# A change to a kernel

A Trainium2 kernel in raw Bass. Each change is traced through the code before it is run; then its result is given, and at the end why.

## The inputs

From the reference program:

~~~python
D_MODEL = 1024
BATCH = 1
SEQ = 512
DEPTH = 2
RET_HEADS = 4
RET_QK_DIM = D_MODEL // RET_HEADS
RET_V_DIM = 2 * RET_QK_DIM
RET_QK_W = RET_HEADS * RET_QK_DIM
RET_V_W = RET_HEADS * RET_V_DIM
RET_CHUNK = 128
ROPE_BASE = 10000.0
SB_HEADS = 16
SB_DIM = 64
SB_W = SB_HEADS * SB_DIM
SB_BLOCK = 128
D_FF = 4 * D_MODEL
N_MOD = 6
EPS = 1e-6
GN_EPS = 1e-5
IN_SPLITS = (RET_QK_W, RET_QK_W, RET_V_W, RET_V_W, SB_W, SB_W, SB_W, D_MODEL, D_MODEL)
IN_W = sum(IN_SPLITS)
kernel_name = "hybrid_retention_stickbreaking_gated_block"
_drawn_inputs = setup_inputs
def setup_inputs(seed: int = 0) -> dict:
    key = jax.random.key(seed)
    ks = jax.random.split(key, 16)
    f32 = jnp.float32
    def w(k, shape, fan_in):
        return jax.random.normal(k, shape, f32) * (fan_in ** -0.5)
    def gain(k, shape):
        return 1.0 + 0.02 * jax.random.normal(k, shape, f32)
    return {
        "x": jax.random.normal(ks[0], (BATCH, SEQ, D_MODEL), f32),
        "c": jax.random.normal(ks[1], (BATCH, D_MODEL), f32),
        "norm_mix_g": gain(ks[2], (DEPTH, D_MODEL)),
        "w_in": w(ks[3], (DEPTH, D_MODEL, IN_W), D_MODEL),
        "w_ret_out": w(ks[4], (DEPTH, RET_V_W, D_MODEL), RET_V_W),
        "w_sb_out": w(ks[5], (DEPTH, SB_W, D_MODEL), SB_W),
        "w_mix_out": w(ks[6], (DEPTH, D_MODEL, D_MODEL), D_MODEL),
        "norm_mlp_g": gain(ks[7], (DEPTH, D_MODEL)),
        "w_up": w(ks[8], (DEPTH, D_MODEL, D_FF), D_MODEL),
        "w_down": w(ks[9], (DEPTH, D_FF, D_MODEL), D_FF),
        "w_ada": w(ks[10], (DEPTH, D_MODEL, N_MOD * D_MODEL), D_MODEL),
        "b_ada": 0.02 * jax.random.normal(ks[11], (DEPTH, N_MOD * D_MODEL), f32),
        "final_g": gain(ks[12], (D_MODEL,)),
    }
def setup_inputs(seed=0):
    import zlib
    import numpy as np
    out = dict(_drawn_inputs(seed))
    spreads = {}
    factors = {'norm_mix_g': 3.283, 'norm_mlp_g': 2.876, 'final_g': 2.878}
    for name, (base, spread) in spreads.items():
        noise = np.random.default_rng([zlib.crc32(name.encode()), seed]).standard_normal(out[name].shape)
        drawn = base * np.exp(spread * noise) if base else spread * noise
        out[name] = __import__('jax').numpy.asarray(drawn.astype(out[name].dtype))
    for name, factor in factors.items():
        out[name] = (out[name] * factor).astype(out[name].dtype)
    return out
~~~

## The kernel

This version passes the check below. Parts that the changes do not touch are left out, as marked.

~~~python
import math
from contextlib import ExitStack
import numpy as np
import concourse.bass as bass
from concourse import mybir
P = 128
D = 1024
SEQ = 512
DEPTH = 2
KT = D // P
TB = SEQ // P
UNIT = 256
# ... lines 13 to 16 left out
D_FF = 4096
QUARTERS = D_FF // D
MODS = 6
SHIFT1, SCALE1, GATE1, SHIFT2, SCALE2, GATE2 = range(MODS)
# ... lines 21 to 30 left out
MIX = SB_OUT + 4
MLP = MIX + 4
# ... lines 33 to 62 left out
PAIRS = KT // 2
T1, T2, T3, T4 = range(4)
DOWN = 4
SEVEN_UNITS = ([8 * f + m for f in range(1, QUARTERS) for m in range(DOWN)]
               + [8 * f + DOWN + d for f in range(QUARTERS - 1) for d in (1, 2, 3)])
# ... lines 68 to 70 left out
def is_seven(unit):
    return unit - MLP in SEVEN_RANK
def seven(layer, f, j):
    return SEVENS * layer + SEVEN_RANK[8 * f + j]
def plain(pair, unit):
    layer, at = divmod(2 * pair + unit, LAYER_UNITS)
    return layer * (LAYER_UNITS - SEVENS) + sum(not is_seven(n) for n in range(at))
def low_order(layer):
    order, pair = [], layer * LAYER_PAIRS
# ... lines 80 to 95 left out
def hybrid_trunk(nc, x, c, norm_mix_g, w_in, w_ret_out, w_sb_out, w_mix_out, norm_mlp_g,
# ... lines 97 to 102 left out
    with ctx:
# ... lines 104 to 111 left out
        y_hi = sb("y_hi", [P, KT, SEQ], f32r)
        y_lo = sb("y_lo", [P, KT, SEQ], f32r)
        first_y = nc.alloc_sbuf_tensor_at("first_y", [P, 2, KT, SEQ], f32, offset=y_base)
        ya_base = nc.sbuf_base
        ya = sb("ya", [P, KT, SEQ])
# ... lines 117 to 130 left out
        t_hi = nc.alloc_sbuf_tensor_at("t_hi", [P, 4, PAIRS, HALF], f32r, offset=slab_base)
        t_lo = nc.alloc_sbuf_tensor_at("t_lo", [P, 4, PAIRS, HALF], f32r, offset=work_base + 4 * 2048)
        wx_hi, wx_lo = (nc.alloc_sbuf_tensor_at(name, [P, 3, PAIRS, P], f32r, offset=ya_base + 4 * 3 * PAIRS * P * i)
                        for i, name in enumerate(("wx_hi", "wx_lo")))
        tu_hi = [h_hi[:, 0:KT:2, HALF:SEQ], h_lo[:, 0:KT:2, HALF:SEQ],
                 nc.alloc_sbuf_tensor_at("tu_hi3", [P, PAIRS, HALF], f32r, offset=slab_base + 4 * 4 * PAIRS * HALF)[:, :, :],
                 nc.alloc_sbuf_tensor_at("tu_hi4", [P, PAIRS, HALF], f32r, offset=work_base + 4 * 1024)[:, :, :]]
        tu_lo = [nc.alloc_sbuf_tensor_at(f"tu_lo{i + 1}", [P, PAIRS, HALF], f32r, offset=at)[:, :, :]
                 for i, at in enumerate([work_base + 4 * (6144 + PAIRS * HALF * n) for n in range(3)]
                                        + [ya_base + 4 * 2 * 3 * PAIRS * P])]
# ... lines 141 to 143 left out
        before = sb("before", [P, P + 1])
# ... lines 145 to 172 left out
        x_tok = ya[:, :, :].rearrange("p a b -> p (a b)").rearrange("p (t d) -> p t d", t=TB)
        qk = part(0, 4, SEQ)
        qk_hi = y_hi[:, 4:8, :]
        v_lo = y_lo[:, 4:8, :]
        g_ret = part(4096, TB, SEQ)
        p_ret = part(P_AT, CAUSAL)
        p_hi = y_hi[:, 4:8, :].rearrange("p a b -> p (a b)")[:, 0:CAUSAL]
# ... lines 180 to 191 left out
        causal_t, carry_t = slab[:, 0:CAUSAL], slab[:, CAUSAL:2 * CAUSAL]
        logits = slab[:, 2 * CAUSAL:4 * CAUSAL].rearrange("p (a n) -> p a n", a=2)
        gate_t = part(8704, SEQ)
        sg = part(0, KT, SEQ)
        merged_t = part(4096, 2, SEQ)
        relu_t = part(0, 2, SEQ)
        u_t = part(1024, 2, SEQ)
        y_T = part(2048, KT, SEQ)
# ... lines 200 to 205 stand in the diff
            return w_raw[:, s, :, :].rearrange("p k n -> p (k n)").rearrange("p (i q n) -> p q i n", i=PAIRS, q=4)
        A11, A21, A12, A22 = range(4)
        proj = ctx.enter_context(nc.psum_tensor("proj", [P, 2, SEQ], f32))
        att = ctx.enter_context(nc.psum_tensor("att", [P, 6, SEQ], f32))
        att_flat = att[:, :, :].rearrange("p b n -> p (b n)")
        at_layer = (part(6144, 2, SEQ), part(7168, SEQ))
        at_mlp = (part(0, 2, SEQ), part(1024, SEQ))
        TAIL_BANKS = (4, 5)
# ... lines 214 to 218 left out
        def sums_24(j):
            return (proj[:, :, :] if 1 <= j < DOWN else att[:, 4:6, :]).rearrange("p a (i n) -> p a i n", i=PAIRS)
# ... lines 221 to 263 left out
        bank_free = [sem("bank_free0"), sem("bank_free1")]
# ... lines 265 to 279 left out
        u_ready, u_half, u_split = sem("u_ready"), sem("u_half"), sem("u_split")
# ... lines 281 to 284 left out
        b12_copied, tu_made, tu_half, tu_ready = sem("b12_copied"), sem("tu_made"), sem("tu_half"), sem("tu_ready")
# ... lines 286 to 364 left out
        def _(pool):
# ... lines 366 to 383 left out
            pool.memset(ya[:, :, :], 0.0).then_inc(ya_cleared, 1)
# ... lines 385 to 424 left out
        def _(act):
# ... lines 426 to 433 left out
            def square(n, k, buffers):
                if k >= 2:
                    act.wait_ge(sq_used, SUMMED[n] + max(2, k - 1))
                act.activation(buffers[0][:, k % 2, :], x_T[:, k, :], ACT.Square).then_inc(squared, 1 if k < 6 else 2)
            def square_half(n, k, t, buffers):
                act.wait_ge(sq_used, SUMMED[n] + k - 1)
                act.activation(buffers[0][:, k % 2, HALVES[t]], x_T[:, k, HALVES[t]], ACT.Square).then_inc(squared, 1)
            for k in range(KT):
                if k % 2:
                    act.wait_ge(x_turned, k + 1)
                    act.activation(x_T[:, k, :], att[:, k % 6, :], ACT.Copy).then_inc(x_ready, 1)
# ... lines 445 to 456 left out
            def split_half(pair, unit, j, kh):
# ... lines 458 to 460 left out
                act.activation(w_hi[:, 2 * s + j, ks, :], w_raw[:, s, ks, P * j:P * (j + 1)],
                               ACT.Copy).then_inc(hi_ready, 1)
            def seven_split(layer, f, j, which):
                s, slot = j % 2, 2 * (j % 2)
                q = seven(layer, f, j)
                if which == 0:
                    act.wait_ge(raw_in[s], 16 * (layer * LAYER_PAIRS + 4 * f + (MLP + j) // 2 + 1))
# ... lines 468 to 480 left out
            def products(pair, unit, j):
                act.wait_ge(proj_done, 2 * plain(pair, unit) + j + 1)
            def added(pair, unit, half):
                act.wait_ge(bank_free[half], plain(pair, unit) + 2)
# ... lines 485 to 489 left out
            def copy_rows(i):
                act.wait_ge(rows_done, i + 1)
                cols = P * FIRST_PIECES[i][2]
                act.activation(row_sum[:, i % 2, 0:cols], att[:, 4 + i % 2, 0:cols], ACT.Copy).then_inc(rows_copied, 1)
# ... lines 494 to 539 left out
            def square_part(n, k, t, buffers):
                added_before = 3 * t + k - 2 if k >= 6 else k - 2
                act.wait_ge(sq_used, SUMMED[n] + 1 + added_before)
                act.activation(buffers[0][:, k % 2, HALVES[t]], x_T[:, k, HALVES[t]], ACT.Square).then_inc(squared, 1)
# ... lines 544 to 576 left out
            def copy_ada(layer, i, batch):
                act.wait_ge(ada_added, 6 * layer + 3 * i + batch + 1)
                act.activation(ada_rows[:, :], att[:, ADA_BANK, 0:UNIT], ACT.Copy).then_inc(ada_copied, 1)
# ... lines 580 to 583 left out
            for layer in range(DEPTH):
# ... lines 585 to 604 left out
                for i in range(RET_LOOPS):
                    pair = first + RET_PAIRS * i
                    for j in range(2):
# ... lines 608 to 624 left out
                        for n in range(2):
                            act.wait_ge(qk_rotated, 2 * head + n + 1)
                            act.activation(qk_hi[:, 2 * n:2 * n + 2, :], qk[:, 2 * n:2 * n + 2, :],
                                           ACT.Copy).then_inc(qk_half, 1)
# ... lines 629 to 634 left out
                        for t in (2, 3, 0, 1):
                            act.activation(v_hi[:, t, :], v_of(t), ACT.Copy).then_inc(v_half, 1)
                        for half in range(2):
                            split_weights(pair, u + 5, half)
                        for n, j in enumerate((0, 1, 3, 2)):
                            act.wait_ge(probs_made, 4 * head + n + 1)
                            act.activation(p_hi[:, OFF[j]:OFF[j] + WID[j]], p_ret[:, OFF[j]:OFF[j] + WID[j]],
                                           ACT.Copy).then_inc(probs_half, 1)
# ... lines 643 to 661 left out
                def store_k(pair, unit, half):
                    products(pair, unit, half)
                    act.activation(k_hi[:, half, :], proj[:, half, :], ACT.Copy).then_inc(k_half, 1)
# ... lines 665 to 669 left out
                def store_v(pair, unit, half, to=v_next):
                    products(pair, unit, half)
                    act.activation(to[:, 2 * half:2 * half + 2, :],
                                   proj[:, half, :].rearrange("p (a n) -> p a n", a=2),
                                   ACT.Copy).then_inc(bank_free[half], 1)
# ... lines 675 to 687 left out
                def head_pair_out(n, tile):
                    act.wait_ge(sb_done, n + 1)
                    act.activation(y_hi[:, tile, :], att[:, SB_OUT_BANK:SB_OUT_BANK + 1, :], ACT.Copy).then_inc(sb_half, 1)
# ... lines 691 to 702 left out
                def group(pair, g, at, last):
                    n = 8 * layer + 2 * g
                    logs(n)
                    for half in range(2):
                        act.wait_ge(gate_used, 8 * layer + 2 * g + half + 1)
                        products(pair, at, half)
                        act.activation(gate_t, proj[:, half, :], ACT.Sigmoid).then_inc(bank_free[half], 1)
# ... lines 710 to 715 left out
                    if last:
                        for half in range(2):
                            gate(pair, at + 1, half, sg[:, half, :], bank_free[half])
# ... lines 719 to 728 left out
                    if last:
                        products(pair, at + 2, 0)
                        act.activation(sg[:, 2, :], proj[:, 0, :], ACT.Sigmoid).then_inc(bank_free[0], 1)
                        split_weights(pair, at + 4, 0)
                        products(pair, at + 2, 1)
                        act.activation(sg[:, 3, :], proj[:, 1, :], ACT.Sigmoid).then_inc(bank_free[1], 1)
# ... lines 735 to 738 left out
                        gate(pair, at + 3, 0, sg[:, 4, :], bank_free[0])
                        gate(pair, at + 3, 1, sg[:, 5, :], bank_free[1])
# ... lines 741 to 753 left out
                for half in range(2):
                    gate(first, GB_LAST, half, sg[:, 6 + half, :], bank_free[half])
                for m in range(4):
                    for half in range(2):
                        act.wait_ge(merged_sum, KT * layer + 2 * m + half + 1)
                        act.activation(h_hi[:, 2 * m + half, :], merged_t[:, half, :], ACT.Copy).then_inc(merged_half, 1)
# ... lines 760 to 767 left out
                def split_t(which):
                    act.wait_ge(t_made, 4 * layer + which + 1)
                    act.activation(t_hi[:, which, :, :], t_sum[:, which, :, :], ACT.Copy).then_inc(t_half, 1)
                def split_tu(f, which):
                    n = (QUARTERS - 1) * layer + f
                    act.wait_ge(tu_made, 4 * PAIRS * n + 4 * (PAIRS - 1) + which + 1)
                    act.activation(tu_hi[which], tu_sum[which], ACT.Copy).then_inc(tu_half, 1)
                def high_u(f, k):
                    act.wait_ge(u_ready, KT * (4 * layer + f) + k + 1)
                    if k % 2 == 0 and f < QUARTERS - 1:
                        act.activation(tu_sum[T3][:, k // 2, :], u_bank(0)[:, HALF:SEQ], ACT.Copy).then_inc(b12_copied, 1)
                    act.activation(y_hi[:, k, :], u_bank(k), ACT.Copy).then_inc(u_half, 1)
                def relu_second(q):
                    act.wait_ge(made[4], q + 1)
                    act.wait_ge(joined_22, q + 1)
                    act.activation(relu_t[:, 1, :], att[:, q % 2, :], ACT.Relu).then_inc(u_relued, 1)
                def seven_unit(pair, f, j):
                    q, up = seven(layer, f, j), j < DOWN
                    after_up, after_seven = 1 <= j < DOWN, j != DOWN + 1
                    def ahead(which):
                        if is_seven(MLP + 8 * f + j + 1):
                            seven_split(layer, f + (j + 1) // 8, (j + 1) % 8, which)
                        elif which in (0, 4):
                            split_weights(pair, MLP + j + 1, which // 4)
                    if after_seven:
                        act.wait_ge(made[7], q)
                    else:
                        products(pair, MLP + DOWN, 1)
                    ahead(0)
                    if after_up:
                        high_u(f, 2 * j - 2)
                    act.wait_ge(made[1], q + 1)
# ... lines 800 to 810 stand in the diff
                    elif after_seven:
                        act.wait_ge(made[4], q)
                    ahead(4)
                    act.wait_ge(made[6], q + 1)
                    if q > 0:
                        act.wait_ge(joined_12, q)
                    act.activation(relu_t[:, 0, HALF:SEQ], chain_bank(q), ACT.Copy).then_inc(sixth_copied, 1)
                    if after_up:
                        high_u(f, 2 * j - 1)
                    act.wait_ge(made[3], q + 1)
                    ahead(3)
                    if up:
                        act.wait_ge(joined_11, q + 1)
                        act.wait_ge(joined_12, q + 1)
                        act.activation(relu_t[:, 0, :], FIRST_TILE, ACT.Relu).then_inc(u_relued, 1)
                def up(pair, f):
                    for m in range(DOWN):
                        if f > 0:
                            seven_unit(pair, f, m)
                            continue
                        for half in range(2):
# ... lines 832 to 839 stand in the diff
                                split_t(2 * (m - 2) + half)
                def down(pair, f):
                    q = seven(layer, f, DOWN + 1)
                    if f > 0:
                        high_u(f, KT - 2)
                        act.wait_ge(made[7], q)
                        seven_split(layer, f, DOWN + 1, 0)
                        relu_second(q - 1)
# ... lines 848 to 853 stand in the diff
                    split_tu(f, T2)
                    seven_split(layer, f, DOWN + 1, 3)
                    split_tu(f, T3)
                    split_tu(f, T4)
                    for d in (1, 2, 3):
                        seven_unit(pair, f, DOWN + d)
                def last_down(pair, f):
                    q = seven(layer, f, DOWN - 1)
                    high_u(f, KT - 2)
                    act.wait_ge(made[7], q + 1)
                    split_weights(pair, MLP + DOWN + 1, 0)
                    relu_second(q)
                    high_u(f, KT - 1)
                    split_weights(pair, MLP + DOWN + 1, 1)
                    if layer < DEPTH - 1:
                        products(pair, MLP + DOWN, 0)
                        act.dma_start(rope_t, rope).then_inc(rope_in, 16)
                    for m in range(2 if layer < DEPTH - 1 else 3):
                        for half in range(2):
                            products(pair, MLP + DOWN + m, half)
                            if m < 2:
                                split_weights(pair, MLP + DOWN + m + 2, half)
                            added(pair, MLP + DOWN + m, half)
                            square(2 * layer + 2, 2 * m + half, at_layer)
                    if layer < DEPTH - 1:
                        norm_tail(2 * layer + 2, pair, MLP + 6, at_layer)
                    else:
                        final_tail(2 * DEPTH, pair, MLP + 7, at_layer)
                for f in range(QUARTERS - 1):
                    up(first + 4 * f, f)
                    down(first + 4 * f, f)
                up(first + 4 * (QUARTERS - 1), QUARTERS - 1)
                last_down(first + 4 * (QUARTERS - 1), QUARTERS - 1)
# ... lines 887 to 890 left out
        def _(pe):
# ... lines 892 to 931 left out
            def first_products(ks, js=(0, 1)):
                for j in js:
                    if ks[0] == 0:
                        pe.wait_ge(lo_ready, 2 * (j + 1) + LO_CREDIT)
                        pe.wait_ge(bank_free[j], 1)
# ... lines 937 to 989 left out
            def half_unit(pair, unit, j, hi, lo, tile_ready=None, between=None, between_at=KT // 2):
# ... lines 991 to 993 left out
                pe.wait_ge(bank_free[j], plain(pair, unit) + 1)
# ... lines 995 to 1006 left out
            def first_unit(pair, unit, hi, lo, tile_ready, steps, used=None, first_bank=None):
                k0 = 0
                for step in steps:
                    for j in range(2):
                        slot = 2 * (unit % 2) + j
                        if k0 == 0:
                            pe.wait_ge(lo_ready, 8 * pair + 4 * unit + 2 * (j + 1) + LO_CREDIT)
                            if j == 1 or first_bank is None:
                                pe.wait_ge(bank_free[j], plain(pair, unit) + 1)
# ... lines 1016 to 1026 left out
            def v_units(pair, unit):
                for kh in range(2):
                    pe.wait_ge(lo_ready, 8 * pair + 4 * (unit + 1) + 2 * (kh + 1) + LO_CREDIT)
                    for k in range(KH * kh, KH * (kh + 1)):
                        for t in range(TB):
                            if k == 0 and t in (0, 3):
                                pe.wait_ge(bank_free[t // 2], plain(pair, unit) + 1)
# ... lines 1034 to 1041 left out
            def token_unit(pair, unit):
                slot = 2 * (unit % 2)
                pe.wait_ge(lo_ready, 8 * pair + 4 * unit + 4 + LO_CREDIT)
                for t in range(TB):
                    if t % 2 == 0:
                        pe.wait_ge(bank_free[t // 2], plain(pair, unit) + 1)
# ... lines 1048 to 1060 left out
            def tail_units(n, pair, unit, hi, lo, buffers):
                for t in range(2):
                    for m in range(2):
                        for j in range(2):
# ... lines 1065 to 1067 left out
                            if m == 0:
                                pe.wait_ge(bank_free[j], plain(pair, unit) + 1 + t)
# ... lines 1070 to 1099 left out
            def turn_first_tokens(pair, unit):
                pe.wait_ge(x_normed, NORM_STEPS * 2 * DEPTH + KT)
                for t in range(2):
                    for k in range(KT):
                        if t == 0 and k % 4 == 0:
                            pe.wait_ge(bank_free[k // 4], plain(pair, unit) + 2)
# ... lines 1106 to 1108 left out
            def final_unit(pair, unit, hi, lo, buffers):
                for t in range(2):
                    for j in range(2):
# ... lines 1112 to 1114 left out
                        if t == 0:
                            pe.wait_ge(lo_ready, 8 * pair + 4 * unit + 2 * (j + 1) + LO_CREDIT)
                            pe.wait_ge(bank_free[j], plain(pair, unit) + 1)
# ... lines 1118 to 1125 left out
            def normed_unit(n, pair, unit, buffers):
                for t in range(2):
                    k0 = 0
                    for step in (1, 1, 1, 1, 1, 1, 1, 1) if t == 0 else (1, 1, 1, 1, 4):
                        for j in range(2):
                            slot = 2 * (unit % 2) + j
                            if t == k0 == 0:
                                pe.wait_ge(lo_ready, 8 * pair + 4 * unit + 2 * (j + 1) + LO_CREDIT)
                                pe.wait_ge(bank_free[j], plain(pair, unit) + 1)
# ... lines 1135 to 1145 left out
            for layer in range(DEPTH):
                first = layer * LAYER_PAIRS
                for i in range(RET_LOOPS):
                    pair = first + RET_PAIRS * i
                    for h in range(2):
# ... lines 1151 to 1173 left out
                        pe.wait_ge(bank_free[1], plain(pair, u + 4) + 1)
# ... lines 1175 to 1203 left out
                def scores(n, g, tile):
                    q_pair, q_unit = (first + 2 * (g - 1), SB_LOOP + 3) if g else (first, SB_FIRST + 2)
                    pe.wait_ge(bank_free[tile], plain(q_pair, q_unit) + 2)
# ... lines 1207 to 1288 left out
                def tile_read(f, j, tile):
                    if j < DOWN:
                        pe.wait_ge(u_ready, KT * (4 * layer + f) + 2 * j + tile + 1)
                    else:
                        pe.wait_ge(x_added, 2 * (DOWN_SEVENS * layer + DOWN_RANK[8 * f + j]) + tile + 1)
                def wait_t(f, j, which):
                    if j == DOWN + 1:
                        pe.wait_ge(tu_ready, 4 * ((QUARTERS - 1) * layer + f) + which + 1)
                    elif f == 1 and j == 0:
                        pe.wait_ge(t_ready, 4 * layer + which + 1)
                def fourth(pair, f, j):
                    q, s = seven(layer, f, j), j % 2
                    wait_t(f, j, T4)
                    pe.wait_ge(lo_ready, 8 * pair + 4 * (MLP + j) + 4 + LO_CREDIT)
                    pe.wait_ge(joined_22, q + 1)
                    half_product(4, wide, in_slot(2 * s + 1, 1), t_block(j < DOWN, T4), chain_bank(q), False, True)
                def seven_unit(pair, f, j):
                    q, s, up = seven(layer, f, j), j % 2, j < DOWN
                    pe.wait_ge(seven_lo, 3 * q + 1)
                    if j >= 2 and j != DOWN + 1 and j != DOWN + 2:
                        tile_read(f, j - 2, 1)
                    elif j == 0:
                        tile_read(f - 1, DOWN + 2, 1)
                    elif j == 1:
                        tile_read(f - 1, DOWN + 3, 1)
                    elif f > 0:
                        tile_read(f, j - 3, 1)
                    half_product(1, wide, in_slot(2 * s, 0), block_of(up, 0, 0), chain_bank(q), True, False)
                    wait_t(f, j, T1)
                    pe.wait_ge(seven_lo, 3 * q + 3)
                    if q > 0:
                        pe.wait_ge(joined_12, q)
                    half_product(5, wx, in_extra(0), t_block(up, T1), FIFTH, True, False)
                    if j == 0:
                        fourth(pair - 4, f - 1, DOWN + 3)
                    elif j != DOWN + 1:
                        fourth(pair, f, j - 1)
                    wait_t(f, j, T2)
                    pe.wait_ge(sums_lo, q + 1)
                    pe.wait_ge(first_copied, q + 1)
                    half_product(6, wx, in_extra(1), t_block(up, T2), chain_bank(q), False, False)
                    pe.wait_ge(fifth_copied, q + 1)
                    half_product(3, wx, in_extra(2), block_of(up, 1, 1), FIFTH, False, True)
                    if j == 0:
                        tile_read(f - 1, DOWN + 3, 0)
                    elif j != DOWN + 1:
                        tile_read(f, j - 1, 0)
                    elif f > 0:
                        tile_read(f, DOWN - 1, 0)
                    half_product(2, wide, in_slot(2 * s, 1), block_of(up, 1, 0), FIRST_TILE[:, 0:HALF], True, True)
                    wait_t(f, j, T3)
                    pe.wait_ge(sixth_copied, q + 1)
                    half_product(7, wide, in_slot(2 * s + 1, 0), t_block(up, T3), chain_bank(q), False, False)
                def quarter(pair, f):
# ... lines 1343 to 1349 left out
                    for m in range(4 if f < QUARTERS - 1 else 2 if layer < DEPTH - 1 else 3):
# ... lines 1351 to 1353 left out
                        for half in range(2):
                            begins = m == half == 0
                            half_unit(pair, MLP + DOWN + m, half, y_hi, y_lo,
                                      (lambda k: pe.wait_ge(u_split, KT * (4 * layer + f) + k + 1)) if begins else None,
# ... lines 1358 to 1378 left out
        def _(dve):
# ... lines 1380 to 1383 left out
            for s in range(2):
                dve.sem_inc(bank_free[s], 1)
# ... lines 1386 to 1394 left out
            dve.tensor_tensor(c_act[:, :], c_act[:, :], vecs[:, 0, :], ALU.mult).then_inc(c_ready, 1)
# ... lines 1396 to 1438 left out
            def first_scale(k):
# ... lines 1440 to 1443 left out
                dve.scalar_tensor_tensor(att[:, 2 + k % 2, :], x_T[:, k, :], n_scale[:, k:k + 1], att[:, 0, :],
                                         ALU.mult, ALU.mult).then_inc(x_normed, 2)
            def first_low(k):
                dve.wait_ge(h_half, 2 * (k + 1))
                dve.scalar_tensor_tensor(h_lo[:, k, :], att[:, 2 + k % 2, :], n_shift[:, k:k + 1], h_hi[:, k, :],
                                         ALU.add, ALU.subtract).then_inc(h_ready, 2)
            def first_rooted(k):
                dve.tensor_tensor(x_rooted[:, k - 4, :], x_T[:, k, :], att[:, 0, :], ALU.mult).then_inc(x_normed, 2)
# ... lines 1452 to 1456 left out
            def first_rest(k):
                own.settle()
                dve.wait_ge(h_half, 2 * (k + 1))
                dve.tensor_tensor(h_lo[:, k, :], att[:, 2 + k % 2, :], h_hi[:, k, :], ALU.subtract).then_inc(h_ready, 2)
# ... lines 1461 to 1498 left out
            def products(pair, unit, half):
                dve.wait_ge(proj_done, 2 * plain(pair, unit) + half + 1)
            def taken(pair, unit, half):
                dve.wait_ge(bank_free[half], plain(pair, unit) + 2)
            def free(ins, half):
                ins.then_inc(bank_free[half], 1)
            def add_to_x(pair, unit, half, k, gate_col):
                products(pair, unit, half)
                free(dve.scalar_tensor_tensor(x_T[:, k, :], proj[:, half, :], mod[:, ds(gate_col + k, 1)],
                                              x_T[:, k, :], ALU.mult, ALU.add), half)
            def add_tail(n, j, t, pair, unit, gate_col):
# ... lines 1510 to 1513 left out
                else:
                    products(pair, unit, j)
                    dve.scalar_tensor_tensor(x, tail_late(j), gate, x, ALU.mult, ALU.add).then_inc(tail_added, 1)
            def scale_step(n, g):
# ... lines 1518 to 1522 left out
                dve.scalar_tensor_tensor(scaled(g), x_T[:, k, HALVES[t]], n_scale[:, ds(KT * n + k, 1)],
                                         rstd_of(t), ALU.mult, ALU.mult).then_inc(x_normed, 1)
            def low_step(n, g):
                k, t = g % KT, g // KT
                dve.wait_ge(h_half, NORM_STEPS * n + g + 1)
                dve.scalar_tensor_tensor(h_lo[:, k, HALVES[t]], scaled(g), n_shift[:, ds(KT * n + k, 1)],
                                         h_hi[:, k, HALVES[t]], ALU.add, ALU.subtract).then_inc(h_ready, 1)
# ... lines 1530 to 1534 left out
            def add_part(n, k, t, pair, unit, gate_col):
# ... lines 1536 to 1543 left out
                ins.then_inc(bank_free[j] if m == 0 else tail_added if t else late_free, 1)
# ... lines 1545 to 1579 left out
            def apply_gain(k, cols):
                dve.tensor_scalar(y_T[:, k, cols], x_T[:, k, cols], vecs[:, 5, k:k + 1], None,
                                  ALU.mult).then_inc(x_normed, 1)
            def store_first(t, turned):
                dve.wait_ge(y_turned, turned)
                dve.tensor_scalar(x_tok[:, t, 0:SEQ], turned_out(t, 0), final_rstd(t), None,
                                  ALU.mult).then_inc(y_stored_dve, 1)
            def final_tail(n, pair, unit, gate_col, buffers):
                add_square(n, 5, buffers)
                add_tail(n, 0, 0, pair, unit, gate_col)
                dve.wait_ge(bank_free[0], plain(pair, unit) + 2)
# ... lines 1591 to 1593 left out
                dve.wait_ge(bank_free[1], plain(pair, unit) + 2)
# ... lines 1595 to 1608 left out
            for layer in range(DEPTH):
                first = layer * LAYER_PAIRS
                dve.sem_inc(ada_summed, ADA_CREDIT)
                for i in range(RET_LOOPS):
                    pair = first + RET_PAIRS * i
                    for h in range(2):
                        head = 4 * layer + 2 * i + h
                        u = 6 * h
                        def low_v(n, t):
                            dve.wait_ge(v_half, 4 * head + n + 1)
                            dve.tensor_tensor(v_lo[:, t, :], v_of(t), v_hi[:, t, :], ALU.subtract
                                              ).then_inc(*((v_taken, 1) if t < 2 else (bank_free[t - 2], 2)))
# ... lines 1621 to 1637 left out
                        for n in range(2):
                            dve.wait_ge(qk_half, 2 * head + n + 1)
                            dve.tensor_tensor(qk_lo[:, 2 * n:2 * n + 2, :], qk[:, 2 * n:2 * n + 2, :],
                                              qk_hi[:, 2 * n:2 * n + 2, :], ALU.subtract).then_inc(qk_ready, 1)
# ... lines 1642 to 1648 left out
                        for j in (0, 1, 3, 2):
                            dve.tensor_tensor(p_ret[:, OFF[j]:OFF[j] + WID[j]], att_flat[:, OFF[j]:OFF[j] + WID[j]],
                                              decay_t[:, 0:WID[j]], ALU.mult).then_inc(probs_made, 1)
# ... lines 1652 to 1681 left out
                        for t in range(TB):
                            dve.tensor_scalar(qk[:, t, :], att[:, RET_BANKS[t], :], moments[:, t, 0:1],
                                              ret_rstd[:, t:t + 1], ALU.subtract, ALU.mult).then_inc(ret_normed, 1)
# ... lines 1685 to 1688 left out
                        for e in range(4):
# ... lines 1690 to 1695 left out
                            dve.tensor_tensor(y_lo[:, 4 * h + e, :], gated_t, y_hi[:, 4 * h + e, :],
                                              ALU.subtract).then_inc(ret_gated, 1)
# ... lines 1698 to 1714 left out
                def log_weights(n, a):
# ... lines 1716 to 1720 left out
                    dve.tensor_tensor(logits[:, a, :], scores_of(a), logits[:, a, :],
                                      ALU.subtract).then_inc(logits_ready, 1)
# ... lines 1723 to 1725 left out
                def low_output(n, tile):
                    dve.wait_ge(sb_half, n + 1)
                    dve.tensor_tensor(y_lo[:, tile, :], att[:, SB_OUT_BANK:SB_OUT_BANK + 1, :], y_hi[:, tile, :],
                                      ALU.subtract).then_inc(sb_ready, 1)
# ... lines 1730 to 1750 left out
                def group(pair, g, at, last):
                    n = 8 * layer + 2 * g
                    for half in range(2):
                        log_weights(n, half)
                        taken(pair, at, half)
                        dve.tensor_tensor(ya[:, ds(2 * g + half, 1), :], ya[:, ds(2 * g + half, 1), :],
                                          gate_t.rearrange("p (a n) -> p a n", a=1), ALU.mult).then_inc(gate_used, 1)
# ... lines 1758 to 1778 left out
                gates = MODS * KT * layer
                for m in range(6):
                    for half in range(2):
                        k = 2 * (m % 4) + half
                        if m < 4:
                            products(first, SB_OUT + m, half)
                            free(dve.tensor_tensor(merged_t[:, half, :], proj[:, half, :], sg[:, k, :], ALU.mult), half)
                            taken(first, SB_OUT + m, half)
                            dve.tensor_tensor(merged_t[:, half, :], merged_t[:, half, :], ya[:, k, :],
                                              ALU.add).then_inc(merged_sum, 1)
                            dve.wait_ge(merged_half, KT * layer + k + 1)
                            dve.tensor_tensor(h_lo[:, k, :], merged_t[:, half, :], h_hi[:, k, :],
                                              ALU.subtract).then_inc(merged_ready, 1)
                        else:
                            add_square(2 * layer + 1, k - 1, at_mlp)
                            add_to_x(first, SB_OUT + m, half, k, gates + KT * GATE1)
                norm_tail(2 * layer + 1, first, MIX + 2, gates + KT * GATE1, at_mlp)
                def sum_t(which):
# ... lines 1797 to 1799 left out
                    if which in (T1, T3):
                        b, a = ((b12, b11), (b22, b12))[which // 2]
                        own.link(dve.tensor_tensor(t[which], b[0], a[0], ALU.subtract))
                        own.link(dve.tensor_tensor(t[which], t[which], b[1], ALU.add))
                        ins = dve.tensor_tensor(t[which], t[which], a[1], ALU.subtract)
                    else:
                        b = (b22, b21)[which // 2]
                        dve.wait_ge(t_made, 4 * layer + which)
                        own.link(dve.tensor_tensor(t[which], b[0], t[(T1, T2)[which // 2]], ALU.subtract))
                        ins = dve.tensor_tensor(t[which], t[which], b[1], ALU.add)
                    ins.then_inc(t_made, 1)
                def low_t(which):
                    dve.wait_ge(t_half, 4 * layer + which + 1)
                    dve.tensor_tensor(t_lo[:, which, :, :], t_sum[:, which, :, :], t_hi[:, which, :, :],
                                      ALU.subtract).then_inc(t_ready, 1)
                def sum_weights_13(f, j):
                    q, s, block = seven(layer, f, j), j % 2, raw_block(j % 2)
                    dve.wait_ge(raw_in[s], 16 * (first + 4 * f + (MLP + j) // 2 + 1))
                    if q > 0:
                        dve.wait_ge(seven_lo, 3 * q - 1)
                    dve.tensor_tensor(third, block[:, A11, :, :], block[:, A21, :, :], ALU.subtract).then_inc(sums_made, 1)
                    dve.tensor_tensor(block[:, A21, :, :], block[:, A21, :, :], block[:, A22, :, :],
                                      ALU.add).then_inc(sums_made, 1)
                def sum_weights_24(f, j):
                    q, block = seven(layer, f, j), raw_block(j % 2)
                    dve.wait_ge(sums_made, 4 * q + 2)
                    dve.tensor_tensor(sums_24(j)[:, 0, :, :], block[:, A21, :, :], block[:, A11, :, :],
                                      ALU.subtract).then_inc(sums_made, 1)
                    dve.wait_ge(sums_made, 4 * q + 3)
                    dve.tensor_tensor(sums_24(j)[:, 1, :, :], block[:, A12, :, :], sums_24(j)[:, 0, :, :],
                                      ALU.subtract).then_inc(sums_made, 1)
                def low_sums(f, j):
                    dve.wait_ge(seven_hi, 5 * seven(layer, f, j) + 5)
                    dve.tensor_tensor(wx_lo[:, 1:3, :, :], sums_24(j), wx_hi[:, 1:3, :, :],
                                      ALU.subtract).then_inc(sums_lo, 1)
                def low_u(f, k):
                    dve.wait_ge(u_half, KT * (4 * layer + f) + k + 1)
                    dve.tensor_tensor(y_lo[:, k, :], u_bank(k), y_hi[:, k, :], ALU.subtract).then_inc(u_split, 1)
                def sum_tu(f, i, which, even, odd):
                    n = 4 * PAIRS * ((QUARTERS - 1) * layer + f) + 4 * i
                    t = [t[:, i, :] for t in tu_sum]
                    early, late = HALVES
                    if which == T1:
                        a, b = even[:, late] if f == 0 else t[T3], even[:, early]
                    elif which == T2:
                        dve.wait_ge(tu_made, n + 1)
                        a, b = odd[:, late], t[T1]
                    elif which == T3:
                        a, b = odd[:, late], even[:, late] if f == 0 else t[T3]
                    else:
                        dve.wait_ge(tu_made, n + 2)
                        a, b = odd[:, early], t[T2]
                    dve.tensor_tensor(t[which], a, b, ALU.subtract).then_inc(tu_made, 1)
                def low_tu(f, which):
                    n = (QUARTERS - 1) * layer + f
                    dve.wait_ge(tu_half, 4 * n + which + 1)
                    dve.tensor_tensor(tu_lo[which], tu_sum[which], tu_hi[which], ALU.subtract).then_inc(tu_ready, 1)
                def square_first(f, m):
                    dve.wait_ge(u_relued, 2 * (4 * ((QUARTERS - 1) * layer + f - 1) + m) + 1)
                    dve.tensor_tensor(u_bank(0), relu_t[:, 0, :], FIRST_TILE, ALU.mult).then_inc(u_ready, 1)
                def square_second(f, m):
                    q = seven(layer, f, m)
                    dve.wait_ge(u_relued, 2 * (4 * ((QUARTERS - 1) * layer + f - 1) + m) + 2)
                    dve.tensor_tensor(u_bank(1), relu_t[:, 1, :], att[:, q % 2, :], ALU.mult).then_inc(u_ready, 1)
# ... lines 1864 to 1867 left out
                def first_of_u(f, m):
                    low_u(f, 2 * m)
                    if f < QUARTERS - 1:
                        dve.wait_ge(b12_copied, PAIRS * ((QUARTERS - 2) * layer + f - 1) + m + 1)
                        sum_tu(f, m, T1, u_bank(0), None)
                def second_of_u(f, m):
                    low_u(f, 2 * m + 1)
                    if f < QUARTERS - 1:
                        for which in (T2, T3, T4):
                            sum_tu(f, m, which, None, u_bank(1))
                def add_tile(f, j, tile):
# ... lines 1879 to 1886 left out
                    dve.scalar_tensor_tensor(x_T[:, k, :], bank, mod[:, ds(gates + KT * GATE2 + k, 1)],
                                             x_T[:, k, :], ALU.mult, ALU.add).then_inc(x_added, 1)
                def seven_unit(f, j):
                    q = seven(layer, f, j)
                    nf, nj = f + (j + 1) // 8, (j + 1) % 8
                    before_seven, after_up = is_seven(MLP + 8 * nf + nj), 1 <= j < DOWN
                    before = (f, j - 1) if j > 0 else (f - 1, 7)
                    after_down = not after_up and j != DOWN + 1
                    if after_up:
                        square_first(*before)
                    elif after_down:
                        add_tile(*before, 0)
                    if j != DOWN + 1:
                        join_22(q - 1)
                    if before_seven:
                        sum_weights_13(nf, nj)
                        sum_weights_24(nf, nj)
                    if after_up:
                        first_of_u(*before)
                        square_second(*before)
# ... lines 1907 to 1914 stand in the diff
                                      ALU.add).then_inc(joined_11, 1)
                    dve.wait_ge(made[3], q + 1)
                    dve.wait_ge(sixth_copied, q + 1)
                    dve.tensor_tensor(FIRST_TILE[:, HALF:SEQ], relu_t[:, 0, HALF:SEQ], FIFTH,
# ... lines 1919 to 1947 stand in the diff
                        join_22(seven(layer, f, 3))
                    sum_weights_13(f, DOWN + 1)
                    if f > 0:
                        first_of_u(f, 3)
                        square_second(f, 3)
                        second_of_u(f, 3)
# ... lines 1954 to 1966 stand in the diff
                    first_of_u(f, 3)
                    square_second(f, 3)
                    second_of_u(f, 3)
                    for m in range(2 if layer < DEPTH - 1 else 3):
                        for half in range(2):
                            k = 2 * m + half
                            add_square(2 * layer + 2, k - 1, at_layer)
                            add_to_x(pair, MLP + DOWN + m, half, k, gates + KT * GATE2)
                            if layer < DEPTH - 1:
                                dve.memset(ya[:, 2 * k, :], 0.0)
                                dve.memset(ya[:, 2 * k + 1, :], 0.0)
                            else:
                                taken(pair, MLP + DOWN + m, half)
                                apply_gain(k, slice(0, SEQ))
                    if layer < DEPTH - 1:
                        norm_tail(2 * layer + 2, pair, MLP + 6, gates + KT * GATE2, at_layer)
# ... lines 1983 to 1991 stand in the diff
    inv_freq = np.power(np.float32(10000.0), -np.arange(half, dtype=np.float32) / np.float32(half))
    angle = inv_freq[:, None] * np.arange(SEQ, dtype=np.float32)[None, :]
    return np.stack([np.cos(angle), np.sin(angle)], axis=1).astype(np.float32)
def decay_tables():
    gamma = 1.0 - 2.0 ** (-5.0 - np.arange(RET_HEADS))
    rel = np.arange(SEQ)[None, None, :] - np.arange(P)[:, None, None]
    table = np.where(rel >= 0, gamma[None, :, None] ** np.maximum(rel, 0), 0.0) * RET_QK ** -0.5
    return table.astype(np.float32)
# ... lines 2000 to 2014 left out
~~~

## The check

Each version is built for the chip and then run in the instruction-level simulator with its race detector on. The run must end, and the outputs must be finite and agree with the reference within bounds. A version can fail by a data race, a semaphore race, a deadlock, NaN or inf, wrong values, a read of memory that it has not written, or a refusal by the build. The simulator fills memory that was never written with NaN and refuses most reads of bytes that still belong to an earlier tile.

## Change 1, to the kernel above

~~~diff
--- before.py
+++ after.py
@@ -200,6 +200,7 @@
         t_sum = part(2048, 4, PAIRS, HALF)
         tu_sum = [part(6144 + PAIRS * HALF * n, PAIRS, HALF) for n in range(3)] + [
             ya[:, 6:8, :].rearrange("p a n -> p (a n)").rearrange("p (i n) -> p i n", i=PAIRS)]
+        u_pairs = [ya[:, 2 * m:2 * m + 2, :] for m in range(3)] + [u_t]
         third = decay_t[:, :].rearrange("p (i n) -> p i n", i=PAIRS)
         fifth = ada_rows[:, :]
         def raw_block(s):
@@ -800,11 +801,11 @@
                     if q > 0:
                         act.wait_ge(joined_11, q)
                     act.activation(relu_t[:, 0, 0:HALF], chain_bank(q), ACT.Copy).then_inc(first_copied, 1)
-                    ahead(1)
                     act.wait_ge(made[5], q + 1)
                     if q > 0:
                         act.wait_ge(joined_22, q)
                     act.activation(fifth, FIFTH, ACT.Copy).then_inc(fifth_copied, 1)
+                    ahead(1)
                     ahead(2)
                     if after_up:
                         relu_second(q - 1)
@@ -832,8 +833,10 @@
                             k = 2 * m + half
                             products(pair, MLP + m, half)
                             act.activation(relu_t[:, half, :], proj[:, half, :], ACT.Relu).then_inc(bank_free[half], 1)
-                            act.wait_ge(u_ready, KT * (4 * layer + f) + k + 1)
-                            act.activation(y_hi[:, k, :], u_t[:, half, :], ACT.Copy).then_inc(u_half, 1)
+                            act.wait_ge(bank_free[half], plain(pair, MLP + m) + 2)
+                            act.activation(u_pairs[m][:, half, :], relu_t[:, half, :], ACT.Square).then_inc(u_ready, 1)
+                            act.wait_ge(u_ready, KT * 4 * layer + k + 1)
+                            act.activation(y_hi[:, k, :], u_pairs[m][:, half, :], ACT.Copy).then_inc(u_half, 1)
                             if m < 3:
                                 split_weights(pair, MLP + m + 2, half)
                             if m >= 2:
@@ -848,6 +851,7 @@
                         high_u(f, KT - 1)
                     else:
                         seven_split(layer, f, DOWN + 1, 0)
+                        act.wait_ge(tu_made, 4 * (PAIRS * (QUARTERS - 1) * layer + 3))
                     for which in (1, 2, 4):
                         seven_split(layer, f, DOWN + 1, which)
                     split_tu(f, T1)
@@ -1907,8 +1911,12 @@
                         second_of_u(*before)
                     elif after_down:
                         add_tile(*before, 1)
-                    if f == 0 and j > DOWN:
-                        low_t(j - DOWN)
+                    if j == DOWN + 1:
+                        low_tu(f, T4)
+                    if f == 0 and j >= DOWN + 2:
+                        low_t(j - DOWN - 2)
+                    elif f == 1 and j < 2:
+                        low_t(T3 + j)
                     dve.wait_ge(made[2], q + 1)
                     dve.wait_ge(first_copied, q + 1)
                     dve.tensor_tensor(FIRST_TILE[:, 0:HALF], relu_t[:, 0, 0:HALF], FIRST_TILE[:, 0:HALF],
@@ -1919,29 +1927,20 @@
                                       ALU.add).then_inc(joined_12, 1)
                     if before_seven:
                         low_sums(nf, nj)
-                def up(pair, f):
+                def up(f):
                     for m in range(DOWN):
                         if f > 0:
                             seven_unit(f, m)
                             continue
                         for half in range(2):
-                            k = 2 * m + half
-                            taken(pair, MLP + m, half)
-                            if m > 0 and half == 0:
-                                dve.wait_ge(tu_made, 4 * (PAIRS * (QUARTERS - 1) * layer + m))
-                            dve.tensor_tensor(u_t[:, half, :], relu_t[:, half, :], relu_t[:, half, :],
-                                              ALU.mult).then_inc(u_ready, 1)
-                            n = KT * 4 * layer + k
-                            dve.wait_ge(u_half, n + 1)
-                            dve.tensor_tensor(y_lo[:, k, :], u_t[:, half, :], y_hi[:, k, :],
-                                              ALU.subtract).then_inc(u_split, 1)
-                            if half == 1:
-                                for which in range(4):
-                                    sum_tu(0, m, which, u_t[:, 0, :], u_t[:, 1, :])
                             if m in (1, 2):
                                 sum_t(2 * (m - 1) + half)
-                            elif k == 6:
-                                low_t(T1)
+                            k = 2 * m + half
+                            dve.wait_ge(u_half, KT * 4 * layer + k + 1)
+                            dve.tensor_tensor(y_lo[:, k, :], u_pairs[m][:, half, :], y_hi[:, k, :],
+                                              ALU.subtract).then_inc(u_split, 1)
+                        for which in range(4):
+                            sum_tu(0, m, which, u_pairs[m][:, 0, :], u_pairs[m][:, 1, :])
                 def down(pair, f):
                     if f > 0:
                         square_first(f, 3)
@@ -1954,13 +1953,13 @@
                     sum_weights_24(f, DOWN + 1)
                     low_tu(f, T1)
                     low_tu(f, T2)
-                    add_to_x(pair, MLP + DOWN, 0, 0, gates + KT * GATE2)
                     low_sums(f, DOWN + 1)
                     low_tu(f, T3)
-                    low_tu(f, T4)
-                    add_to_x(pair, MLP + DOWN, 1, 1, gates + KT * GATE2)
-                    for d in (1, 2, 3):
-                        seven_unit(f, DOWN + d)
+                    seven_unit(f, DOWN + 1)
+                    for half in range(2):
+                        add_to_x(pair, MLP + DOWN, half, half, gates + KT * GATE2)
+                    seven_unit(f, DOWN + 2)
+                    seven_unit(f, DOWN + 3)
                 def last_down(pair, f):
                     square_first(f, 3)
                     join_22(seven(layer, f, 3))
@@ -1983,9 +1982,9 @@
                     else:
                         final_tail(2 * DEPTH, pair, MLP + 7, gates + KT * GATE2, at_layer)
                 for f in range(QUARTERS - 1):
-                    up(first + 4 * f, f)
+                    up(f)
                     down(first + 4 * f, f)
-                up(first + 4 * (QUARTERS - 1), QUARTERS - 1)
+                up(QUARTERS - 1)
                 last_down(first + 4 * (QUARTERS - 1), QUARTERS - 1)
 def rope_tables():
     half = RET_QK // 2
~~~

### Trace

1. The hunks in order.
 (a) `u_pairs`: three pairs in `ya[:, 0:6, :]`, plus `u_t`.
 (b) act `seven_unit`: `ahead(1)` moves after the `fifth` copy.
 (c) act `up`, f = 0: act waits on `bank_free`, squares `relu_t` into `u_pairs[m]` and increments `u_ready`; the copy to `y_hi` reads `u_pairs`.
 (d) act `down`, f = 0: a new wait on `tu_made`, 12 beyond the layer base.
 (e) dve `seven_unit`: `low_tu(f, T4)` at j = 5; `low_t` moves to f = 0, j = 6, 7 and f = 1, j = 0, 1.
 (f) dve `up`: squares, `taken`, the `tu_made` wait and `low_t(T1)` go; `sum_t` moves earlier; reads use `u_pairs`.
 (g) dve `down`: `low_tu(f, T4)` leaves, and both `add_to_x` follow `seven_unit(f, DOWN + 1)`.
 (h) The calls lose `pair`.

2. Hunk (a), aliases. `wx_hi` and `wx_lo` take 4*3*4*128 = 6144 bytes each from `ya_base`, so 12288 bytes in all, exactly `ya` tiles 0..5, which are `u_pairs[0..2]`. `tu_sum[T4]` is tiles 6 and 7, disjoint from them. Could `seven_split` overwrite live pairs? Its `wx` parts follow the new wait for `tu_made` 4*3 = 12 in layer 0. Twelve means `sum_tu` for m = 0, 1, 2 is finished, and the `y_lo` subtracts of those pairs precede those sums on the strictly FIFO VectorE queue. The hunk (d) wait closes this. For layer 1 the base is 4*4*3 = 48, matching the 16 increments in each of three quarters.

3. Was `ya` free when act first writes `u_pairs[0]`? Its last printed readers are the merges, `ya[:, k, :]` with `merged_sum`. Act waited for every `merged_sum` up to KT * layer + 8 when making `h_hi`. That orders the write.

4. Hunk (c), same-engine reads. Square reads `relu_t` just written by act, and `bank_free[half]` at `plain + 2` counts that Relu's own increment. The copy to `y_hi` waits `u_ready` at KT*4*layer + k + 1, Square's own increment. The next Relu into the same half comes after that wait. Both closed. DVE reads `u_pairs` after `u_half` k + 1, which follows act's observed Square.

5. `u_ready` now has two incrementing engines. DVE's first increment is `square_first(1, 0)`, after its wait for `u_half` 8 in quarter 0, itself after act's eighth increment. In layer 1, act starts after `high_u` has observed all DVE increments of layer 0. No mixed meeting is seen.

6. Hunk (f), `sum_t`. Act at m = 2, half 0 calls `split_t(0)`, needing `t_made` 1. DVE makes `sum_t(0)` at m = 1, half 0, after `u_half` 2, which act gave in m = 0. At m = 3, half 1 act wants `t_made` 4, which DVE makes at m = 2, half 1, after `u_half` 5. No cycle here. Lines 1797-1799 are left out, so the inner waits of `sum_t` are not judged.

7. Hunk (g), `T4` of the u sums. PE needs `tu_ready` 4 in `fourth(pair, 0, 5)`, called from its `seven_unit(…, 6)`. DVE issues `low_tu(0, T4)` inside `seven_unit(0, 5)`, before `made[2]`. That comes early enough. Act's `split_tu(f, T4)` precedes act's `seven_unit` for j = 5 + 1, in the loop over d, d = 1 first, so it is available.

8. Hunk (e), `low_t`. Count the `t_ready` increments in layer 0: f = 0, j = 6 gives T1 (1); f = 0, j = 7 gives T2 (2); f = 1, j = 0 gives T3 (3); f = 1, j = 1 gives T4 (4). Previously T1 came at k = 6 and T2, T3, T4 at j = 5, 6, 7 of f = 0, so all four were issued before quarter 1.

9. PE side at f = 1, j = 0 (q = 3, after units 5, 6, 7 of f = 0 with ranks 0, 1, 2). It waits `t_ready` 1 before product 5, 2 before product 6, 3 before product 7. DVE issues `low_t(T3)` in its own (1, 0) before waiting `made[2]`. Is something ahead of it dependent on product 7 of (1, 0)? `after_down` is true, so the work ahead is `add_tile` of (0, 7), `join_22(2)` and weight sums, all about earlier products or other data. T3 is reachable.

10. PE at f = 1, j = 1 (q = 4) issues products 1 and 5, then `fourth(pair, f, j - 1)`, which is `fourth(pair, 1, 0)`. There `wait_t(f, j, T4)` takes `elif f == 1 and j == 0` and becomes `pe.wait_ge(t_ready, 4 * layer + which + 1)`, that is 4. Only DVE's `low_t(T4)` supplies the fourth increment.

11. What stands before `low_t(T4)` on DVE in `seven_unit(1, 1)`? `after_up` is true and `before` is (1, 0). The order is `square_first(1, 0)`, `join_22(3)`, weight sums for (1, 2), `first_of_u(1, 0)`, `square_second(1, 0)`, `second_of_u(1, 0)`, and only then `elif f == 1 and j < 2: low_t(T3 + j)`. `square_second(1, 0)` waits `u_relued` at 2*(4*0 + 0) + 2 = 2.

12. Who brings `u_relued` to 2? Act's first increment comes in unit (1, 0), `FIRST_TILE` Relu. The second is `relu_second(q - 1)` in act's unit (1, 1), with q - 1 = 3: `act.wait_ge(made[4], q + 1)` needs `made[4]` = 4, the fourth products of ranks 0, 1, 2 and 3. Rank 3 is (1, 0), the very `fourth(pair, 1, 0)` of step 10. Act's later Relu cannot supply it, since act stands at this wait in program order.

13. Could the fourth product be issued elsewhere for (1, 0)? PE calls it only for `j - 1` in the next unit, or `pair - 4, f - 1, 7` at j = 0. Only the unit (1, 1) call covers it. Could `t_ready` already hold 4 from another source? In layer 0 the printed increments are the four `low_t` calls only, and three have run. PE waits for DVE's `low_t(T4)`, DVE waits for act's `relu_second(3)`, and act waits for PE's fourth product. The cycle is closed, independent of timing.

14. Remaining hunks. (b) `ahead(1)` after `fifth` leaves `made[5]` and `fifth_copied` free of that split. Product 5 of the current unit belongs to already split weights, so no new cycle is evident. In (g), `add_to_x` for MLP + DOWN reads `proj`, while unit 5 sums its successor's weights in `att[:, 4:6, :]` because j = 6 is outside 1..3. `add_to_x` is not upstream of anything found in unit 5; the full waits of the half products are left out. (h) only drops an argument that is no longer used.

15. Weighing. The aliases, the same-engine squares and the semaphore sharing close. The three-engine cycle in layer 0, quarter 1, unit 1 is certain on every schedule and comes before any output is stored. No race was found ahead of it in the printed lines. The forecast is a deadlock.

Verdict before the run: it deadlocks (chance of passing: 3 in 100).

### Result

The version deadlocked.

~~~text
DeadlockException: Deadlock detected!
simulate(): machine quiescent with 11 timeline(s) still parked — deadlock:
  Core 0: ACT waits for PE, PE waits for DVE, DVE waits for ACT.
  Core 0: ACT is stuck at I-3712 (EventSemaphore, just before kernel.py:784): made4 (Sem208) is 3 and must be >= 4. PE I-10950 (Matmult, kernel.py:1279) would add 1, but comes 12 instructions after I-10938, where PE is stuck; 38 more instructions would add to it.
  Core 0: PE is stuck at I-10938 (EventSemaphore, just before kernel.py:1279): t_ready (Sem195) is 3 and must be >= 4. DVE I-21627 (TensorTensor, kernel.py:1817) would add 1, but comes 5 instructions after I-21618, where DVE is stuck; 4 more instructions would add to it.
  Core 0: DVE is stuck at I-21618 (TensorTensor, kernel.py:1867): u_relued (Sem215) is 1 and must be >= 2. ACT I-3713 (Activation, kernel.py:784) would add 1, but comes 1 instruction after I-3712, where ACT is stuck; 46 more instructions would add to it.
  Core 0: SP is stuck at I-271 (DMACopy, kernel.py:314): lo_ready (Sem137) is 288 
~~~

## Trying a fix

Steps 10 to 13 found this fault. The made4 wait at 3 of 4 is step 12's relu_second(3), t_ready at 3 of 4 is the T4 wait of step 10, and u_relued at 1 of 2 is square_second(1, 0) of step 11. Moving T4 beside T3 gives PE its fourth count before those waits.

~~~diff
--- before.py
+++ after.py
@@ -1916,6 +1916,7 @@
                     if f == 0 and j >= DOWN + 2:
                         low_t(j - DOWN - 2)
-                    elif f == 1 and j < 2:
-                        low_t(T3 + j)
+                    elif f == 1 and j == 0:
+                        low_t(T3)
+                        low_t(T4)
                     dve.wait_ge(made[2], q + 1)
                     dve.wait_ge(first_copied, q + 1)
~~~

low_t(T4) now runs in DVE's unit (1, 0), waiting only for t_half 4, which act gives in quarter 0. PE then has t_ready 4 before fourth(pair, 1, 0), and the total stays four per layer. T4 has its own slice of t_lo, so no new overlap appears. The remaining risk is a fault that the deadlock hid in later quarters or layer 1, where several bank definitions are left out. Chance of passing: 82 in 100.

The patched version passed the check.

The run confirms that the fourth `t_ready` count was the missing one, and the check found no second fault behind it; the patched version was not run on a chip. The patch cures the fault and keeps the rest of the change. It gives up only the step to unit (1, 1): T3 and T4 both stand in (1, 0), ahead of its `made[2]` wait. T4 at the head of DVE's unit (1, 1) would also precede the blocked square.

## Why change 1 failed

Rule, from the code: each engine meets its waits in program order, so an increment must not stand behind a wait that needs its consumer's later work. Before the change, `low_t(j - DOWN)` gave `T4` already at f = 0, j = 7, ahead of all of quarter 1. A chip would hang too (not run): the Trainium skill's page "Debugging Trainium Hangs" names unsatisfiable semaphore waits as a cause.

The trace in hindsight. Steps 10 to 13 decided it. Step 7 is false in one phrase: "act's `seven_unit` for j = 5 + 1, in the loop over d, d = 1 first". With d = 1 the call is `DOWN + d` = 5, not 6; `split_tu(f, T4)` still precedes it. The result confirms that three of the four `low_t` increments had run, as step 13 says, and that unit (1, 0) let DVE through, as step 9 says. Step 6 left the inner waits of `sum_t` open, and step 14 judged the `ahead(1)` move without the left-out body of `seven_split`. The patched version keeps both places and passed.

To carry over. When a low-half computation is moved later in one engine's unit order, find the first wait for each of its counts on the consumer, then check that nothing ahead of it in its new place waits, directly or through another engine, on work that consumer does after that wait.
